# A change to a kernel

A Trainium2 kernel in raw Bass. Each change is traced through the code before it is run; then its result is given, and at the end why.

## The inputs

From the reference program:

~~~python
D_MODEL = 1024
BATCH = 1
SEQ = 128
DEPTH = 2
DEC_BATCH = 1
DEC_SEQ = 512
PAST_LEN = 128
GRID_W = 64
N_BRANCH = 4
BRANCH_W = 256
CONV_W = 3
GQA_HEADS = 4
GQA_KV_HEADS = 2
GQA_GROUP = GQA_HEADS // GQA_KV_HEADS
GQA_HEAD_DIM = 64
RET_HEADS = 4
RET_KEY_DIM = 64
RET_VAL_DIM = 64
RET_CHUNK = 128
DIFF_HEADS = 4
DIFF_HEAD_DIM = 32
Q_BLOCK = 128
ROPE_THETA = 10000.0
EPS = 1e-6
GQA_Q_W = GQA_HEADS * GQA_HEAD_DIM
GQA_KV_W = GQA_KV_HEADS * GQA_HEAD_DIM
RET_QK_W = RET_HEADS * RET_KEY_DIM
RET_V_W = RET_HEADS * RET_VAL_DIM
DIFF_QK_W = DIFF_HEADS * 2 * DIFF_HEAD_DIM
DIFF_V_W = DIFF_HEADS * 2 * DIFF_HEAD_DIM
IN_WIDTHS = (
    BRANCH_W, BRANCH_W, BRANCH_W, BRANCH_W,
    GQA_Q_W, GQA_KV_W, GQA_KV_W, BRANCH_W,
    RET_QK_W, RET_QK_W, RET_V_W, BRANCH_W,
    DIFF_QK_W, DIFF_QK_W, DIFF_V_W, BRANCH_W,
)
IN_W = sum(IN_WIDTHS)
kernel_name = "hybrid_prefix_diffusion_step"
~~~

The reference program's inputs, by name, type and shape:

~~~text
x_prompt: float32 [1, 128, 1024]
x_sample: float32 [1, 512, 1024]
cache_gqa_k: float32 [1, 2, 128, 2, 64]
cache_gqa_v: float32 [1, 2, 128, 2, 64]
cache_diff_k: float32 [1, 2, 128, 4, 2, 32]
cache_diff_v: float32 [1, 2, 128, 4, 64]
state_ret: float32 [1, 2, 2, 4, 64, 64]
c: float32 [1, 1024]
c_ctx: float32 [1024]
w_ada: float32 [2, 1024, 3072]
b_ada: float32 [2, 3072]
norm_gain: float32 [2, 1024]
w_in: float32 [2, 1024, 3840]
conv_w: float32 [2, 3, 256]
gqa_q_gain: float32 [2, 64]
gqa_k_gain: float32 [2, 64]
ret_decay: float32 [2, 2, 4]
diff_lambda: float32 [2, 4, 32]
diff_norm_gain: float32 [2, 64]
w_branch: float32 [2, 4, 256, 1024]
w_mgate: float32 [2, 1024, 4096]
w_out: float32 [2, 1024, 1024]
final_gain: float32 [1024]
~~~

## The kernel

This version passes the check below. Parts that the changes do not touch are left out, as marked.

~~~python
import math
from contextlib import ExitStack
import concourse.bass as bass
import concourse.mybir as mybir
from concourse.alu_op_type import AluOpType as ALU
ACT = mybir.ActivationFunctionType
AX = mybir.AxisListType
F32 = mybir.dt.float32
F32R = mybir.dt.float32r
P = 128
DM = 1024
KT = DM // P
DEPTH = 2
NT = 5
TOK = NT * P
HALF = TOK // 2
GRID_W = 64
RAW = 2
EARLY = 4
CW = 256
WK = KT + 2
EPS = 1e-6
KEYS = 5 * P
CTX_KEYS = 5
O_SCALE = 2.0 ** -30
LAMBDA_INIT = [0.8 - 0.6 * math.exp(-0.3 * l) for l in range(DEPTH)]
A_BG, A_CG, A_IN, A_GATE = 0, 256, 512, 768
B_Q, B_KV, B_GATE = 1024, 1280, 1536
C_Q, C_K, C_V, C_GATE = 1792, 2048, 2304, 2560
D_Q, D_K, D_V, D_GATE = 2816, 3072, 3328, 3584
R_GAIN, R_BADA, R_CONV, R_CTX, R_C, R_END = 0, 16, 64, 76, 84, 92
C_ID, C_ONE, C_RF, C_GF, C_RB, C_GB, C_POS, C_HALF, C_FOLD, C_END = 0, 128, 256, 384, 512, 640, 768, 772, 780, 782
ROPE_B, ROPE_D = 4 * 2 * 64, 4 * 2 * 32
class Step:
    def __init__(self, kind, l=0, br="", t=0, h=0, n=0, kt=0, what="", part=0, comps=(), src="", col=0, branch=None,
                 c=0, blk=0, half=0, j=0, pi=0, dest="", b=0, k=0, q=0, of=None):
        self.of = of
        self.kind, self.l, self.br, self.t, self.h, self.n, self.kt = kind, l, br, t, h, n, kt
        self.what, self.part, self.comps, self.src, self.col, self.branch = what, part, comps, src, col, branch
        self.c, self.blk, self.half, self.j, self.pi, self.dest, self.b, self.k, self.q = c, blk, half, j, pi, dest, b, k, q
def spread(main, side):
    out, at = [], 0
    for i, m in enumerate(main):
        out += m
        upto = (i + 1) * len(side) // len(main)
        for s in side[at:upto]:
            out += s
        at = upto
    return out
def staged(rows):
    n = max(g for g, _, _ in rows) + 1
    out = [[] for _ in range(n)]
    for g, _, steps in sorted(rows, key=lambda r: (r[0], r[1])):
        out[g] += steps
    return out
def attention_groups(l, br):
    rows = []
    g = 0
    for i, kt in enumerate([0, CTX_KEYS, 1, 2, 3, 4]):
        rows.append((g + i, 5, [Step("cat", l=l, br=br, what="k", kt=kt)]))
        rows.append((g + i + 1, 0, [Step("turn", l=l, br=br, what="k", kt=kt)]))
    g = 7
    parts = 2 if br == "D" else 1
    for t in range(NT):
        for h in range(4):
            if br == "D" and h % 2 == 0:
                rows.append((g, 6, [Step("cat", l=l, br=br, what="q", t=t, part=h // 2)]))
                rows.append((g + 1, 0, [Step("turn", l=l, br=br, what="q", t=t, part=h // 2)]))
            if br == "B" and h == 0:
                rows.append((g, 6, [Step("cat", l=l, br=br, what="q", t=t, part=0)]))
                rows.append((g + 1, 0, [Step("turn", l=l, br=br, what="q", t=t, part=0)]))
            if br == "D" and t > 0:
                rows.append((g + 2, 9, [Step("map", l=l, br=br, t=t, h=h, comps=[0])]))
                rows.append((g + 3, 9, [Step("map", l=l, br=br, t=t, h=h, comps=[1])]))
                e = g + 3
                g += 2
            else:
                rows.append((g + 2, 9, [Step("map", l=l, br=br, t=t, h=h, comps=list(range(parts)))]))
                e = g + 2
                g += 1
            if br == "D":
                rows.append((e + 1, 8, [Step("comb", l=l, br=br, t=t, h=h)]))
                e += 2 if t == 0 else 3
                rows.append((e, 1, [Step("pt", l=l, br=br, t=t, h=h)]))
                rows.append((e + 1, 2, [Step("pv", l=l, br=br, t=t, h=h)]))
                e += 1
            else:
                rows.append((e + 2, 1, [Step("pt", l=l, br=br, t=t, h=h)]))
                rows.append((e + 3, 2, [Step("pv", l=l, br=br, t=t, h=h)]))
                e += 3
            if h == 3:
                rows.append((e + 1, 7, [Step("onorm", l=l, br=br, t=t)]))
                rows.append((e + 3, 3, [Step("yturn", l=l, br=br, t=t)]))
    return staged(rows)
def retention_groups(l):
    rows = []
    for t in range(NT):
        rows.append((t, 5, [Step("kdecay", l=l, t=t)]))
        rows.append((t + 1, 0, [Step("delta", l=l, t=t)]))
    rows.append((NT + 1, 0, [Step("scan", l=l)]))
    g = NT
    for t in range(NT):
        rows.append((g, 6, [Step("qdecay", l=l, t=t)]))
        rows.append((g + 1, 3, [Step("rturn", l=l, t=t)]))
        rows.append((g + 2, 2, [Step("rscore", l=l, t=t)]))
        rows.append((g + 3, 1, [Step("rout", l=l, t=t)]))
        rows.append((g + 3, 7, [Step("onorm", l=l, br="C", t=t)]))
        rows.append((g + 4, 0, [Step("yturn", l=l, br="C", t=t)]))
        g += 2
    return staged(rows)
def make_plan():
    plan = []
    n_chunk = [0]
    def chunk(l, src, col, branch=None):
        c = Step("split", l=l, n=n_chunk[0], src=src, col=col, branch=branch)
        n_chunk[0] += 1
        return c
    early = [chunk(0, "w_ada", c * CW) for c in range(8)]
    later = [(0, c) for c in range(8, 12)] + [(1, c) for c in range(12)]
    for l in range(DEPTH):
        phases = []
        def tok(src, col, dest):
            c = chunk(l, src, col)
            return c, [[Step("ztok", l=l, n=c.n, t=t, dest=dest)] for t in range(NT)]
        def feat(col, dest):
            c = chunk(l, "w_in", col)
            return c, [[Step("zfeat", l=l, n=c.n, blk=b, half=h, dest=dest)] for b in range(2) for h in range(2)]
        def gates(i, pi, q):
            c = chunk(l, "w_mgate", i * DM + q * CW, branch=i)
            return c, [[Step("gate", l=l, n=c.n, blk=b, half=h),
                        Step("branch", l=l, n=c.n, blk=b, half=h, j=2 * q + b, pi=pi)]
                       for b in range(2) for h in range(2)]
        p1 = [tok("w_in", D_K, "dk"), tok("w_in", D_Q, "dq"), tok("w_in", D_V, "dv")]
        p2 = [feat(D_GATE, "gate"), feat(A_CG, "cg"), feat(A_IN, "in"), feat(A_GATE, "agate"), feat(A_BG, "bg")]
        p3 = [gates(0, 0, q) for q in range(4)]
        p4 = [tok("w_in", B_KV, "bkv"), tok("w_in", B_Q, "bq"), feat(B_GATE, "gate")]
        p5 = [gates(3, 1, q) for q in range(4)]
        p6 = [tok("w_in", C_K, "ck"), tok("w_in", C_Q, "cq"), tok("w_in", C_V, "cv"), feat(C_GATE, "gate")]
        p7 = [gates(1, 2, q) for q in range(4)]
        p8 = [gates(2, 3, q) for q in range(4)]
        p9 = []
        for q in range(4):
            c = chunk(l, "w_out", q * CW)
            p9.append((c, [[Step("out", l=l, n=c.n, t=t, q=q)] for t in range(NT)]))
        def units(ch):
            out = []
            for c, us in ch:
                for k, u in enumerate(us):
                    out += [[("chunk", c, 4)] * (k == 0) + [Step("pass", l=l, n=c.n, q=0, of=u[0])], [Step("pass", l=l, n=c.n, q=1, of=u[0])], u]
            return out
        def pair(two):
            (ck, _), (cq, _) = two
            k, q = units(two[:1]), units(two[1:])
            k[0][0], q[0] = ("chunk", ck, 1), q[0][1:]
            q[9] = [("chunk", cq, 1)] + q[9]
            kt, qt = ([sum(x[3 * t:3 * t + 3], []) for t in range(NT)] for x in (k, q))
            out = [kt[0]]
            for t in range(NT - 1):
                out += [kt[t + 1], qt[t]]
            return out + [qt[NT - 1]]
        body = []
        u = units(p1)
        flat = lambda groups: [s for g in groups for s in g]
        if l == 0:
            for c in range(8):
                body += [early[c]] + [Step("hstat", l=l, t=c - 1)] * (1 <= c < 6)
                body += ([Step("adat", l=0, c=c - 1)] if c else []) + [Step("ada", l=0, c=c, n=early[c].n)]
            body += [Step("adat", l=0, c=7), Step("scales", l=l), p1[0][0], Step("hturn", l=l, t=0), Step("hturn", l=l, t=1)]
        pr = pair(p1[:2])
        for i, unit in enumerate(pr):
            body += unit
            if i % 2 == 0 and 2 + i // 2 < NT and (l == 0 or 2 + i // 2 >= 3):
                body += [Step("hturn", l=l, t=2 + i // 2)]
        u = units(p1[2:])
        body += [Step("decays")] * (l == 0)
        for t in range(NT):
            body += flat(u[3 * t:3 * t + 3]) + [Step("vec", l=l, br="D", t=t)]
        if l == 0:
            body += [Step("mask", l=i // 4, h=i % 4) for i in range(4 * DEPTH)]
        dg = attention_groups(l, "D")
        m = units(p2) + units(p3)
        pos = 3 * 16
        for i in range(8):
            m[pos + 1 + i] = m[pos + 1 + i] + [Step("conv", l=l, b=i // 4, part=i % 4)]
        m[pos + 11] = m[pos + 11] + [Step("convend", l=l, b=0), Step("convend", l=l, b=1), Step("ysplit", l=l, br="A")]
        body += spread(m, dg)
        pr = pair(p4[:2])
        pr[0] = pr[0][:2] + [Step("ysplit", l=l, br="D")] + pr[0][2:]
        for i, unit in enumerate(pr):
            body += unit
            if i >= 2 and (i % 2 == 0 or i == 2 * NT - 1):
                body += [Step("vec", l=l, br="B", t=i // 2 - 1 if i % 2 == 0 else NT - 1)]
        body += spread(units(p4[2:]) + units(p5), attention_groups(l, "B"))
        u = units(p6)
        u[0] = u[0] + [Step("ysplit", l=l, br="B")]
        body += flat(u[:45])
        body += spread(u[45:] + units(p7), retention_groups(l))
        side = [[Step("ysplit", l=l, br="C"), Step("xload", l=l)]]
        for k in range(4):
            side += [[Step("gdiag", l=l, k=k)], [Step("gturn", l=l, k=k)]]
        u = units(p8)
        body += side[0] + spread(u, side[1:])
        for kt in range(KT):
            body += [Step("msplit", l=l, kt=kt)]
        u = units(p9)
        body += flat(u[:45])
        for t in range(NT):
            body += flat(u[45 + 3 * t:48 + 3 * t])
            body += [Step("xout", l=l, t=t)]
            if l + 1 < DEPTH:
                body += [Step("scales", l=l + 1)] * (t == 0) + [Step("hstat", l=l + 1, t=t)]
            if l + 1 < DEPTH and t >= 2:
                body += [Step("hturn", l=l + 1, t=t - 2)]
        plan += body
    chunks = [e[1] for e in plan if isinstance(e, tuple)]
    nxt = {c.n: d for c, d in zip(chunks, chunks[1:])}
    out, due, passes = [], [], 0
    for e in plan:
        if isinstance(e, tuple):
            _, c, delay = e
            if later and (c.branch in (1, 2) or (c.src == "w_in" and C_Q <= c.col < D_Q)):
                l, a = later.pop(0)
                due += [(passes + delay + 1, Step("asplit", l=l, c=a)), (passes + delay + 5, Step("ada", l=l, c=a, n=-1)),
                        (passes + delay + 7, Step("adat", l=l, c=a))]
            if c.n in nxt:
                due.append((passes + delay, nxt[c.n]))
            continue
        out.append(e)
        if e.kind == "pass":
            passes += 1
# ... lines 231 to 234 left out
def number(plan):
    n = dict.fromkeys(("big", "big_act", "out", "bk", "merge2", "tg", "tp", "hturn", "to", "sc", "maps", "exps", "rscore",
                       "adat", "pieces", "raw", "pow", "es", "head", "comb", "cat", "hstat", "ysplit", "msplit", "mod",
                       "qturn", "kdecay", "qdecay", "low", "late", "ada", "asplit", "vec", "bkd"), 0)
    raw_total = [0] * EARLY
    chunk_used, low_of = {}, {}
    pieces_of, es_turn, head_to, qslot_sc, last_big = {}, {}, {}, {}, {}
    raws = {}
    for s in plan:
        k = s.kind
        s.before = dict(n)
# ... lines 246 to 287 left out
        if k in ("branch", "ada"):
# ... lines 289 to 295 left out
            else:
                n["bkd"] += 1
        if k == "gate" or (k == "zfeat" and s.dest in ("gate", "agate")):
            s.tg = n["tg"]
            n["tg"] += 1
# ... lines 301 to 311 left out
        if k == "hturn":
            n["hturn"] += 1
        if k in ("pv", "yturn", "delta", "rout", "gturn", "adat"):
            s.to = n["to"]
            n["to"] += 1
        if k in ("map", "rscore"):
# ... lines 318 to 320 left out
            if k == "map":
# ... lines 322 to 326 left out
                n["es"] += len(s.comps)
                assert all(s.es + c < 4 or s.es + c - 4 in es_turn for c in range(len(s.comps)))
                s.e_free = [es_turn.get(s.es + c - 4, 0) for c in range(len(s.comps))]
            else:
# ... lines 331 to 348 left out
        if k == "cat":
            s.cat = n["cat"]
            s.cat_free = n["tp"]
            n["cat"] += 1
        if k == "turn":
            s.cat = n["cat"]
            if s.what == "q":
                s.qs = n["qturn"]
                n["qturn"] += 1
                s.q_free = qslot_sc.get(s.qs - 2, 0)
        if k == "map":
            qt = n["qturn"] - 1
            q = [m for m in plan if m.kind == "turn" and m.what == "q" and (m.l, m.br, m.t) == (s.l, s.br, s.t)
                 and m.part == (s.h // 2 if s.br == "D" else 0)][0]
            s.qs, s.q_need = q.qs, q.tp + 1
            qslot_sc[s.qs] = n["sc"]
        if k in ("hstat", "onorm", "xout", "vec"):
            if k == "hstat" or (k == "onorm" and s.br != "B") or (k == "xout" and s.l == DEPTH - 1) or (k == "vec" and s.br == "B"):
                n["pow"] += 1
                s.pow = n["pow"]
            if k in ("hstat", "vec"):
                n[k] += 1
        if k in ("ysplit", "adat"):
            n[k] += 1
        if k in ("msplit", "kdecay", "qdecay"):
            n[k] += 1
    o_last = {}
    outs = {(s.l, s.t): s.big + 1 for s in plan if s.kind == "out"}
    pows, turned = {}, {}
    for s in plan:
        s.total = n
        if s.kind == "split" and s.n >= 2:
            assert s.used == chunk_used[s.n - 2], s.n
        if s.kind == "yturn":
            o_last[s.t % 2] = s.to + 1
        if s.kind in ("pv", "rout"):
            s.o_free = o_last.get(s.t % 2, 0)
        if s.kind == "hturn":
            s.big0 = outs.get((s.l - 1, s.t), 0)
            s.pow = pows[(s.l, s.t)]
            s.tp_slot = turned.get((s.l, s.t - 2), turned.get((s.l - 1, s.t + 2), 0))
            turned[(s.l, s.t)] = s.tp + 1
        if s.kind == "hstat":
            pows[(s.l, s.t)] = s.pow
    return plan
def build(nc, t_in, t_out, x_mid):
    plan = make_plan()
    ctx = ExitStack()
    with ctx:
        def sb(name, shape, dt=F32):
            return ctx.enter_context(nc.sbuf_tensor(name, shape, dt))
        def bank(name, cols=512):
            return ctx.enter_context(nc.psum_tensor(name, [P, cols], F32))
        def sem(name):
            return ctx.enter_context(nc.semaphore(name))
# ... lines 404 to 439 left out
        kc = sb("kc", [P, 256])
        st = sb("st", [P, 8])
        rs = sb("rs", [P, 8])
        ssum = sb("ssum", [P, 8])
        msq = sb("msq", [P, 8])
# ... lines 445 to 449 left out
        E, PT, CAT = 0, 4 * TOK, 6 * TOK
# ... lines 451 to 459 left out
        def raw_slot(i):
            return w_raw[:, i, 0:KT, :] if i < RAW else mflat[:, KT * CW * (i - RAW):KT * CW * (i - RAW + 1)].rearrange("p (k n) -> p k n", k=KT)
# ... lines 462 to 470 left out
        decay = work[:, PT + 5 * P:PT + 9 * P]
        neg_half, fold = small[:, 0:8], small[0:4, 8:10]
        rt = work[:, E:E + 1024].rearrange("p (k n) -> p k n", k=8)
        states = work[:, E + 1024:E + 2048].rearrange("p (c h n) -> p c h n", c=4, h=4)
# ... lines 475 to 477 left out
        G = [bank("G0"), bank("G1")]
        BK = bank("BK")
        S = bank("S", 1024)
        TP = bank("TP", 1024)
        TO = bank("TO")
# ... lines 483 to 496 left out
        cat_hi, cat_lo, src_ready = sem("cat_hi"), sem("cat_lo"), sem("src_ready")
        pow_ask, pow_done = sem("pow_ask"), sem("pow_done")
        sq_done, dg_done = sem("sq_done"), sem("dg_done")
        hh_done, hl_done = sem("hh_done"), sem("hl_done")
        y_ready, yh_done, yl_done = sem("y_ready"), sem("yh_done"), sem("yl_done")
        mh_done, ml_done = sem("mh_done"), sem("ml_done")
        onorm_done = sem("onorm_done")
        kdec_done, qdec_done, scan_done = sem("kdec_done"), sem("qdec_done"), sem("scan_done")
        diag_done, gbc_done = sem("diag_done"), sem("gbc_done")
        x_added, x_new, stored, cache_out = sem("x_added"), sem("x_new"), [sem(f"stored{t}") for t in range(NT)], sem("cache_out")
        dve_step, act_step, pool_step = sem("dve_step"), sem("act_step"), sem("pool_step")
        setup_act, setup_dve, setup_pe, mod_done = sem("setup_act"), sem("setup_dve"), sem("setup_pe"), sem("mod_done")
        vec_done = sem("vec_done")
        counts = plan[-1].total
        x_tile = lambda l, t: (x_mid[t * P:(t + 1) * P, :] if l else
                               t_in["x_prompt"][0] if t == 0 else t_in["x_sample"][0, (t - 1) * P:t * P, :])
        y_tile = lambda t: t_out["y_prompt"][0] if t == 0 else t_out["y_sample"][0, (t - 1) * P:t * P, :]
        x_mid_tile = lambda t: x_mid[t * P:(t + 1) * P, :]
        vec_index = {}
        for s in plan:
            if s.kind == "vec" and (s.br, s.t) != ("D", 0):
                vec_index[(s.l, s.br, s.t)] = len(vec_index) + 1
        on_index, yt_index = {}, {}
        for s in plan:
            if s.kind == "onorm" and s.br != "B":
                on_index[(s.l, s.br, s.t)] = len(on_index) + 1
            if s.kind == "yturn":
                yt_index[(s.l, s.br, s.t)] = len(yt_index) + 1
        def raw_chunk(s):
            w = t_in["w_ada" if s.kind == "asplit" else s.src][s.l]
            col = s.c * CW if s.kind == "asplit" else s.col
            return w[:, col:col + CW].rearrange("(k p) c -> p k c", p=P)
        block = ctx.enter_context(nc.Block())
        @block.sync
        def _(sp):
            sp.dma_start(table[R_CTX:R_C, :], t_in["c_ctx"].rearrange("(r c) -> r c", c=P)).then_inc(tables_in, 16)
            sp.dma_start(table[R_C:R_END, :], t_in["c"].rearrange("b (r c) -> (b r) c", c=P)).then_inc(tables_in, 16)
            sp.dma_start(cst[:, :], t_in["consts"][:, 0:256]).then_inc(tables_in, 16)
            sp.dma_start(table[R_GAIN:R_BADA, :], t_in["norm_gain"].rearrange("l (r c) -> (l r) c", c=P)).then_inc(tables_in, 16)
            sp.dma_start(table[R_BADA:R_CONV, :], t_in["b_ada"].rearrange("l (r c) -> (l r) c", c=P)).then_inc(tables_in, 16)
            sp.dma_start(table[R_CONV:R_CTX, :], t_in["conv_w"].rearrange("l k (r c) -> (l k r) c", c=P)).then_inc(tables_in, 16)
            sp.dma_start(small[:, :], t_in["consts"][:, C_HALF:C_END]).then_inc(small_in, 16)
# ... lines 539 to 553 left out
        def _(pool):
# ... lines 555 to 559 left out
            for s in plan:
# ... lines 561 to 563 left out
                if s.kind == "split":
                    a, b = s.parts[1]
                    pool.wait_ge(hi_done, s.piece + 2)
                    pool.tensor_tensor(w_lo[:, s.n % 2, a:b, :], raw_slot(s.slot)[:, a:b, :], w_hi[:, s.n % 2, a:b, :].bitcast(F32),
                                       ALU.subtract).then_inc(lo_pool, 1)
                if s.kind == "hstat":
                    if s.t == 0:
                        if s.l > 0:
# ... lines 572 to 576 left out
                        pool.wait_ge(big_evac, s.before["big_act"] + 1)
                        if s.dest == "dk":
                            pool.dma_start(t_out["diff_k"][0, s.l].rearrange("t h c d -> t (h c d)"), za[:, 0, 256:512]).then_inc(cache_out, 16)
                        else:
                            pool.dma_start(t_out["diff_v"][0, s.l].rearrange("t h d -> t (h d)"), zv[:, 0, :]).then_inc(cache_out, 16)
                    if s.dest == "bkv":
                        pool.wait_ge(to_done, s.before["to"])
                        pool.wait_ge(cat_lo, s.before["cat"])
                        pool.dma_start(kc[:, 0:P], t_in["cache_gqa_k"][0, s.l].rearrange("t h d -> t (h d)")).then_inc(cache_in, 16)
                        pool.dma_start(zv[:, NT, 0:P], t_in["cache_gqa_v"][0, s.l].rearrange("t h d -> t (h d)")).then_inc(cache_in, 16)
                        pool.wait_ge(big_evac, s.before["big_act"] + 1)
                        pool.dma_start(t_out["gqa_v"][0, s.l].rearrange("t h d -> t (h d)"), zv[:, 0, 0:P]).then_inc(cache_out, 16)
                    if s.dest == "ck":
                        pool.wait_ge(tp_done, s.before["tp"])
                        for d, (c, p0) in enumerate([(0, 0), (3, 64)]):
                            pool.dma_start(states[p0:p0 + 64, c, :, :], t_in["state_ret"][0, s.l, d].rearrange("h k v -> k h v")).then_inc(state_in, 16)
                if s.kind == "vec" and s.br == "B":
                    pool.wait_ge(pow_ask, s.pow)
                    pool.tensor_tensor(rs[:, 0:6], st[:, 0:6], neg_half[:, 0:6], ALU.pow).then_inc(pow_done, 1)
                    if s.t == 0:
                        pool.wait_ge(vec_done, vec_index[(s.l, "B", 0)])
                        pool.dma_start(t_out["gqa_k"][0, s.l].rearrange("t h d -> t (h d)"), za[:, 0, 256:384]).then_inc(cache_out, 16)
                if s.kind == "hstat":
                    pool.wait_ge(pow_ask, s.pow)
                    pool.tensor_tensor(rs[:, s.t:s.t + 1], st[:, s.t:s.t + 1], neg_half[:, 0:1], ALU.pow).then_inc(pow_done, 1)
                if s.kind == "onorm" and s.br != "B":
                    pool.wait_ge(pow_ask, s.pow)
                    pool.tensor_tensor(rs[:, 0:4], st[:, 0:4], neg_half[:, 0:4], ALU.pow).then_inc(pow_done, 1)
                if s.kind == "delta" and s.t == 0:
                    pool.wait_ge(to_evac, s.to + 1)
                    for d in range(2):
                        pool.dma_start(t_out["state"][0, s.l, d].rearrange("h k v -> k h v"), ctx_state[64 * d:64 * d + 64, :, :]).then_inc(cache_out, 16)
                if s.kind == "xload":
                    pool.wait_ge(to_evac, s.before["to"])
                    pool.wait_ge(tp_evac, s.before["tp"])
                    pool.wait_ge(cache_out, 16 * 6 * (s.l + 1))
                    for t in range(NT):
                        if s.l > 0:
                            pool.wait_ge(stored[t], 16 * s.l)
                        pool.dma_start(x_res[t], x_tile(s.l, t)).then_inc(xr_in, 16)
                if s.kind == "msplit" and s.kt == KT - 1 and s.l == DEPTH - 1:
                    pool.wait_ge(ml_done, KT * (s.l + 1))
                    pool.wait_ge(mh_done, KT * (s.l + 1))
                    pool.dma_start(final_gain, t_in["final_gain"].partition_broadcast(P)).then_inc(gain_in, 16)
                if s.kind == "xout":
                    if s.l == DEPTH - 1:
                        pool.wait_ge(pow_ask, s.pow)
                        pool.tensor_tensor(rs[:, s.t:s.t + 1], st[:, s.t:s.t + 1], neg_half[:, 0:1], ALU.pow).then_inc(pow_done, 1)
                    if s.l < DEPTH - 1:
                        pool.wait_ge(x_added, 4 * NT * s.l + 3 * NT + s.t + 1)
# ... lines 627 to 647 left out
        def cat_source(s):
            if s.what == "k":
                return kc[:, :] if s.kt == 0 else za[:, 0 if s.kt == CTX_KEYS else s.kt, 256:512]
            return za[:, s.t, 128 * s.part:128 * s.part + 128] if s.br == "D" else za[:, s.t, 0:256]
        def cat_tile(s):
            return s.t if s.what == "q" else 0 if s.kt == CTX_KEYS else s.kt
        def e_slot(i):
            return work[:, E + (i % 4) * TOK:E + (i % 4 + 1) * TOK]
        def p_slot(i):
            return work[:, PT + (i % 2) * TOK:PT + (i % 2 + 1) * TOK]
        def y_source(br):
            return merged[:, 2:4, :] if br == "A" else gy[:, :, :]
        A_SLOT = {"bg": 0, "cg": 2, "in": 4, "agate": 6}
        @block.scalar
        def _(act):
            steps = [0]
            def after(ins):
                steps[0] += 1
                ins.then_inc(act_step, 1)
                act.wait_ge(act_step, steps[0])
# ... lines 668 to 680 left out
            for s in plan:
# ... lines 682 to 706 left out
                if k == "split":
# ... lines 708 to 712 left out
                    for a, b in s.parts:
                        raw = raw_slot(s.slot)[:, a:b, :] if b <= KT else w_raw[:, s.slot, a:b, :]
                        nc.scalar.activation(w_hi[:, s.n % 2, a:b, :], raw, ACT.Copy).then_inc(hi_done, 1)
                elif k == "hstat":
                    if s.l == 0:
                        act.wait_ge(x_in[s.t], 16)
                    else:
                        act.wait_ge(x_added, 4 * NT * s.l - NT + s.t + 1)
                        act.wait_ge(ml_done, KT * s.l)
                    if s.before["hstat"]:
                        act.wait_ge(sq_done, s.before["hstat"])
                    nc.scalar.activation(squares, x_res[s.t], ACT.Square, accum_out=ssum[:, s.t:s.t + 1]).then_inc(sq_done, 1)
                elif k == "hturn":
# ... lines 726 to 743 left out
                elif k in ("ztok", "zfeat", "gate"):
# ... lines 745 to 755 left out
                    if k == "zfeat" and s.dest == "gate":
                        act.wait_ge(yl_done, s.before["ysplit"])
                    if k == "gate" or s.dest in ("gate", "agate"):
                        if s.tg >= 2:
                            act.wait_ge(tg_used, s.tg - 1)
# ... lines 761 to 784 left out
                    elif (s.br, cat_tile(s)) == ("D", 0):
# ... lines 786 to 836 left out
                elif k == "msplit":
                    act.wait_ge(tg_used, s.before["tg"])
                    act.wait_ge(big_done, s.before["big"])
                    nc.scalar.activation(h_hi[:, s.kt, :], merged[:, s.kt, :], ACT.Copy).then_inc(mh_done, 1)
                elif k == "xout" and s.l == DEPTH - 1:
                    act.wait_ge(x_added, 4 * NT * (s.l + 1) - NT + s.t + 1)
                    act.wait_ge(sq_done, DEPTH * NT + s.t)
                    act.wait_ge(ml_done, KT * DEPTH)
                    nc.scalar.activation(squares, x_res[s.t], ACT.Square, accum_out=ssum[:, s.t:s.t + 1]).then_inc(sq_done, 1)
        @block.vector
        def _(dve):
            steps = [0]
            def after(*ins):
                for i in ins:
                    i.then_inc(dve_step, 1)
                steps[0] += len(ins)
                dve.wait_ge(dve_step, steps[0])
            V = nc.vector
            def ask_rstd(s, src, m, width, scratch, eps=EPS):
                after(V.tensor_tensor(scratch, src, src, ALU.mult))
                dve.wait_ge(pow_done, s.pow - 1)
                after(V.tensor_reduce(msq[:, 0:m], scratch, AX.X, ALU.add))
                V.tensor_scalar(st[:, 0:m], msq[:, 0:m], 1.0 / width, eps, ALU.mult, ALU.add).then_inc(pow_ask, 1)
                dve.wait_ge(pow_done, s.pow)
            dve.wait_ge(setup_pe, 1)
            V.tensor_copy(cols[:, :], TP[:, 0:R_END]).then_inc(cols_ready, 1)
            dve.wait_ge(tanh_done, 1)
            dve.wait_ge(cols_ready, 1)
            both = cond[:, :, :].rearrange("p k c -> p c k")
            after(V.scalar_tensor_tensor(out=both, in0=tanh_c.rearrange("p (c k) -> p c k", c=2), scalar=1.0,
                                         in1=cols[:, R_CTX:R_END].rearrange("p (c k) -> p c k", c=2), op0=ALU.add, op1=ALU.mult))
            V.tensor_scalar(cond[:, :, :], cond[:, :, :], 0.5, None, ALU.mult).then_inc(cond_ready, 1)
            dve.wait_ge(cond_hi, 1)
            V.tensor_tensor(cond_hl[:, :, 2:4], cond[:, :, :], cond_hl[:, :, 0:2].bitcast(F32), ALU.subtract).then_inc(cond_lo, 1)
            lgf = lg[:, :, :, :].rearrange("p l a h -> p (l a h)")
            lam = rb[:, 0:256].rearrange("p (l a b d) -> p l a b d", l=DEPTH, a=2, b=2)
            for s in plan:
                k = s.kind
                if k == "asplit":
                    dve.wait_ge(ah_done, 2 * s.a + 1)
                    V.tensor_tensor(a_lo[0], w_raw[:, s.slot, 0:4, :], a_hi[:, 0:4].bitcast(F32), ALU.subtract).then_inc(al_done, 1)
# ... lines 878 to 915 left out
                elif k == "scales":
# ... lines 917 to 921 left out
                    V.scalar_tensor_tensor(out=gs[:, :, :], in0=mod[:, s.l, KT:2 * KT, :], scalar=1.0,
                                           in1=cols[:, R_GAIN + KT * s.l:R_GAIN + KT * (s.l + 1)].unsqueeze(2).broadcast_to([P, KT, 2]),
                                           op0=ALU.add, op1=ALU.mult).then_inc(mod_done, 1)
                elif k == "hstat":
                    dve.wait_ge(pow_done, s.pow - 1)
                    dve.wait_ge(sq_done, s.l * NT + s.t + 1)
                    V.tensor_scalar(st[:, s.t:s.t + 1], ssum[:, s.t:s.t + 1], 1.0 / DM, EPS, ALU.mult, ALU.add).then_inc(pow_ask, 1)
                elif k == "hturn":
                    dve.wait_ge(pow_done, s.pow)
                    if s.tp_slot:
                        dve.wait_ge(tp_done, s.tp_slot)
                    if s.l > 0:
                        dve.wait_ge(ml_done, KT * s.l)
                        dve.wait_ge(mh_done, KT * s.l)
                    V.tensor_scalar(diag[:, s.t % 2, :], ident, rs[:, s.t:s.t + 1], None, ALU.mult).then_inc(dg_done, 1)
                    dve.wait_ge(tp_done, s.tp + 1)
                    dve.wait_ge(mod_done, s.l + 1)
# ... lines 939 to 972 left out
                elif k == "conv":
# ... lines 974 to 976 left out
                    w = [cols[:, R_CONV + 6 * s.l + 2 * i + s.b:R_CONV + 6 * s.l + 2 * i + s.b + 1] for i in range(3)]
                    if s.part == 0:
                        after(V.tensor_tensor(g, y, g, ALU.mult))
                        after(V.tensor_scalar(y, g, w[1], None, ALU.mult))
                    if s.part == 1:
                        after(*[V.scalar_tensor_tensor(out=y[:, a + 1:b], in0=g[:, a:b - 1], scalar=w[0], in1=y[:, a + 1:b],
                                                       op0=ALU.mult, op1=ALU.add) for a, b in ((0, P), (P, TOK))])
                    if s.part == 2:
                        after(*[V.scalar_tensor_tensor(out=y[:, a:b - 1], in0=g[:, a + 1:b], scalar=w[2], in1=y[:, a:b - 1],
                                                   op0=ALU.mult, op1=ALU.add) for a, b in ((0, P), (P, TOK))])
                    if s.part == 3:
                        after(V.tensor_tensor(y, y, merged[:, 6 + s.b, :], ALU.mult))
                elif k == "convend":
                    dve.wait_ge(big_evac, s.before["big_act"])
                    V.tensor_tensor(merged[:, 2 + s.b, :], merged[:, 2 + s.b, :], merged[:, s.b, :], ALU.mult).then_inc(y_ready, 1)
                elif k == "ysplit":
                    dve.wait_ge(yh_done, s.before["ysplit"] + 1)
                    V.tensor_tensor(y_lo[:, :, :], y_source(s.br), y_hi[:, :, :].bitcast(F32), ALU.subtract).then_inc(yl_done, 1)
                elif k == "vec":
                    if (s.br, s.t) == ("D", 0):
                        continue
                    m, wd = (16, 32) if s.br == "D" else (6, 64)
                    x = za[:, s.t, 0:m * wd].rearrange("p (m d) -> p m d", m=m)
                    a = ra[:, 0:m * wd].rearrange("p (m d) -> p m d", m=m)
                    b = rb[:, 0:m * wd].rearrange("p (m d) -> p m d", m=m)
                    dve.wait_ge(big_evac, s.before["big_act"])
                    dve.wait_ge(vec_done, vec_index[(s.l, s.br, s.t)] - 1)
                    if s.br == "B":
                        ask_rstd(s, x, 6, 64, a)
                        after(V.tensor_tensor(x, x, rs[:, 0:6].unsqueeze(2).broadcast_to([P, 6, 64]), ALU.mult))
                        i1 = V.tensor_tensor(x[:, 0:4, :], x[:, 0:4, :], qk_gain[:, s.l, 0:1, :].broadcast_to([P, 4, 64]), ALU.mult)
                        i2 = V.tensor_tensor(x[:, 4:6, :], x[:, 4:6, :], qk_gain[:, s.l, 1:2, :].broadcast_to([P, 2, 64]), ALU.mult)
                        if s.t == 0:
                            i1.then_inc(dve_step, 1)
                            steps[0] += 1
                            dve.wait_ge(dve_step, steps[0])
                            i2.then_inc(vec_done, 1)
                            continue
                        after(i1, i2)
                    tab = (rope_d if s.br == "D" else rope_b)[:, s.t - 1, :, :]
                    hw = wd // 2
                    after(V.tensor_tensor(a, x, tab[:, 0:1, :].broadcast_to([P, m, wd]), ALU.mult),
                          V.tensor_tensor(b[:, :, 0:hw], x[:, :, hw:wd], tab[:, 1:2, 0:hw].broadcast_to([P, m, hw]), ALU.mult),
                          V.tensor_tensor(b[:, :, hw:wd], x[:, :, 0:hw], tab[:, 1:2, hw:wd].broadcast_to([P, m, hw]), ALU.mult))
                    V.tensor_tensor(x, a, b, ALU.add).then_inc(vec_done, 1)
                elif k == "cat":
# ... lines 1023 to 1036 left out
                    dve.wait_ge(exp_done, s.exps)
                    r = ratio[:, s.h:s.h + 1]
                    after(V.reciprocal(e_inv[:, col:col + 2], e_sum[:, col:col + 2]))
                    after(V.scalar_tensor_tensor(out=r, in0=e_sum[:, col:col + 1], scalar=e_inv[:, col + 1:col + 2],
                                                 in1=neg_lam[:, s.l:s.l + 1], op0=ALU.mult, op1=ALU.mult))
                    V.scalar_tensor_tensor(out=e_slot(s.es)[:, 0:n], in0=e_slot(s.es + 1)[:, 0:n], scalar=r, in1=e_slot(s.es)[:, 0:n],
                                           op0=ALU.mult, op1=ALU.add).then_inc(comb_done, 1)
                elif k == "pv":
                    col = s.es % 8
                    if s.br == "B":
                        dve.wait_ge(exp_done, s.exps)
                        after(V.reciprocal(e_inv[:, col:col + 1], e_sum[:, col:col + 1]))
                    dve.wait_ge(to_done, s.to + 1)
                    if s.o_free:
                        dve.wait_ge(to_done, s.o_free)
                    V.tensor_scalar(o_s[:, s.t % 2, 64 * s.h:64 * s.h + 64], TO[:, 0:64], e_inv[:, col:col + 1],
                                    O_SCALE if s.br == "D" else 1.0, ALU.mult, ALU.mult).then_inc(to_evac, 1)
                elif k == "onorm" and s.br != "B":
                    dve.wait_ge(to_evac, s.before["to"])
                    o = o_s[:, s.t % 2, :].rearrange("p (h d) -> p h d", h=4)
                    scratch = rb[:, 0:256].rearrange("p (h d) -> p h d", h=4)
                    if s.br == "D":
                        ask_rstd(s, o, 4, 64, scratch, EPS * O_SCALE ** 2)
                        after(V.scalar_tensor_tensor(out=rs[:, 0:4], in0=msq[:, 0:4], scalar=2.0 ** 128 * O_SCALE ** 2, in1=rs[:, 0:4],
                                                     op0=ALU.is_lt, op1=ALU.mult))
                    else:
                        ask_rstd(s, o, 4, 64, scratch)
                    ins = V.tensor_tensor(o, o, rs[:, 0:4].unsqueeze(2).broadcast_to([P, 4, 64]), ALU.mult)
                    if s.br == "D":
                        after(ins)
                        ins = V.tensor_tensor(o, o, d_gain[:, s.l:s.l + 1, :].broadcast_to([P, 4, 64]), ALU.mult)
                    ins.then_inc(onorm_done, 1)
                elif k == "yturn":
                    dve.wait_ge(to_done, s.to + 1)
                    dve.wait_ge(tg_used, s.before["tg"] - 1)
                    y = gy[:, :, s.t * P:(s.t + 1) * P]
                    V.tensor_tensor(y, TO[:, 0:2 * P].rearrange("p (b n) -> p b n", b=2), y, ALU.mult).then_inc(to_evac, 1)
                elif k == "kdecay":
                    dve.wait_ge(big_evac, s.before["big_act"])
                    dve.wait_ge(to_done, s.before["to"])
                    x = za[:, s.t, 256:512].rearrange("p (h d) -> p h d", h=4).unsqueeze(2).broadcast_to([P, 4, 2, 64])
                    V.tensor_tensor(kdec, x, dk[:, s.l, :, :].unsqueeze(3).broadcast_to([P, 4, 2, 64]), ALU.mult).then_inc(kdec_done, 1)
                elif k == "delta":
                    dve.wait_ge(tp_done, s.before["tp"])
# ... lines 1081 to 1130 left out
                elif k == "out":
# ... lines 1132 to 1140 left out
                    V.tensor_tensor(x_res[s.t][:, half], x_res[s.t][:, half], tmp, ALU.add).then_inc(x_added, 1)
                elif k == "xout" and s.l == DEPTH - 1:
                    dve.wait_ge(pow_done, s.pow - 1)
                    dve.wait_ge(sq_done, DEPTH * NT + s.t + 1)
                    V.tensor_scalar(st[:, s.t:s.t + 1], ssum[:, s.t:s.t + 1], 1.0 / DM, EPS, ALU.mult, ALU.add).then_inc(pow_ask, 1)
                    dve.wait_ge(pow_done, s.pow)
                    dve.wait_ge(gain_in, 16)
                    V.scalar_tensor_tensor(out=x_res[s.t], in0=x_res[s.t], scalar=rs[:, s.t:s.t + 1], in1=final_gain, op0=ALU.mult,
                                           op1=ALU.mult).then_inc(x_new, 1)
        @block.tensor
        def _(pe):
            mm = nc.tensor.matmul
            def tp_free(s):
                if s.tp:
                    pe.wait_ge(tp_evac, s.tp)
                if s.tp_h:
                    pe.wait_ge(h_half, s.tp_h)
# ... lines 1158 to 1160 left out
            for s in plan:
# ... lines 1162 to 1288 left out
                elif k == "pv":
# ... lines 1290 to 1296 left out
                    ins.then_inc(to_done, 1)
                elif k == "yturn":
                    pe.wait_ge(to_evac, s.to)
                    if s.br != "B":
# ... lines 1301 to 1345 left out
INS = ["x_prompt", "x_sample", "cache_gqa_k", "cache_gqa_v", "cache_diff_k", "cache_diff_v", "state_ret", "c", "c_ctx",
       "w_ada", "b_ada", "norm_gain", "w_in", "conv_w", "gqa_q_gain", "gqa_k_gain", "ret_decay", "diff_lambda",
       "diff_norm_gain", "w_branch", "w_mgate", "w_out", "final_gain"]
OUTS = [("y_prompt", (1, P, DM)), ("y_sample", (1, 4 * P, DM)), ("gqa_k", (1, DEPTH, P, 2, 64)), ("gqa_v", (1, DEPTH, P, 2, 64)),
        ("diff_k", (1, DEPTH, P, 4, 2, 32)), ("diff_v", (1, DEPTH, P, 4, 64)), ("state", (1, DEPTH, 2, 4, 64, 64))]
def shape_constants(np):
# ... lines 1352 to 1361 left out
    c[0:4, C_FOLD:C_END] = np.tile(np.eye(2), (2, 1))
    tabs = []
    for dim in (64, 32):
# ... lines 1365 to 1368 left out
        tab = np.stack([np.concatenate([cos, cos], -1), np.concatenate([-sin, sin], -1)], 1).astype(f)
        tabs.append(np.ascontiguousarray(tab.reshape(4, P, 2, dim).transpose(1, 0, 2, 3).reshape(P, -1)))
    return c, tabs[0], tabs[1]
def kernel(**inputs):
# ... lines 1373 to 1378 left out
    t_in = {n: nc.dram_tensor("in_" + n, a.shape, F32, kind="ExternalInput").ap() for n, a in arrays.items()}
    t_out = {n: nc.dram_tensor("out_" + n, shape, F32, kind="ExternalOutput").ap() for n, shape in OUTS}
    x_mid = nc.dram_tensor("x_mid", (NT * P, DM), F32, kind="Internal").ap()
# ... lines 1382 to 1385 left out
~~~

## The check

Each version is built for the chip and then run in the instruction-level simulator with its race detector on. The run must end, and the outputs must be finite and agree with the reference within bounds. A version can fail by a data race, a semaphore race, a deadlock, NaN or inf, wrong values, a read of memory that it has not written, or a refusal by the build. The simulator fills memory that was never written with NaN and refuses most reads of bytes that still belong to an earlier tile.

## Change 1, to the kernel above

~~~diff
--- before.py
+++ after.py
@@ -89,7 +89,9 @@
                 rows.append((e + 3, 2, [Step("pv", l=l, br=br, t=t, h=h)]))
                 e += 3
             if h == 3:
-                rows.append((e + 1, 7, [Step("onorm", l=l, br=br, t=t)]))
+                if br == "D":
+                    rows.append((e + 1, 7, [Step("onorm", l=l, br=br, t=t, part=0)]))
+                    rows.append((e + 2, 7, [Step("onorm", l=l, br=br, t=t, part=1)]))
                 rows.append((e + 3, 3, [Step("yturn", l=l, br=br, t=t)]))
     return staged(rows)
 def retention_groups(l):
@@ -104,8 +106,9 @@
         rows.append((g + 1, 3, [Step("rturn", l=l, t=t)]))
         rows.append((g + 2, 2, [Step("rscore", l=l, t=t)]))
         rows.append((g + 3, 1, [Step("rout", l=l, t=t)]))
-        rows.append((g + 3, 7, [Step("onorm", l=l, br="C", t=t)]))
-        rows.append((g + 4, 0, [Step("yturn", l=l, br="C", t=t)]))
+        rows.append((g + 3, 7, [Step("onorm", l=l, br="C", t=t, part=0)]))
+        rows.append((g + 4, 7, [Step("onorm", l=l, br="C", t=t, part=1)]))
+        rows.append((g + 5, 0, [Step("yturn", l=l, br="C", t=t)]))
         g += 2
     return staged(rows)
 def make_plan():
@@ -174,7 +177,7 @@
         u = units(p1[2:])
         body += [Step("decays")] * (l == 0)
         for t in range(NT):
-            body += flat(u[3 * t:3 * t + 3]) + [Step("vec", l=l, br="D", t=t)]
+            body += flat(u[3 * t:3 * t + 3]) + [Step("vec", l=l, br="D", t=t, part=1)]
         if l == 0:
             body += [Step("mask", l=i // 4, h=i % 4) for i in range(4 * DEPTH)]
         dg = attention_groups(l, "D")
@@ -188,9 +191,15 @@
         pr[0] = pr[0][:2] + [Step("ysplit", l=l, br="D")] + pr[0][2:]
         for i, unit in enumerate(pr):
             body += unit
+            t = i // 2 - 1 if i % 2 == 0 else NT - 1
             if i >= 2 and (i % 2 == 0 or i == 2 * NT - 1):
-                body += [Step("vec", l=l, br="B", t=i // 2 - 1 if i % 2 == 0 else NT - 1)]
-        body += spread(units(p4[2:]) + units(p5), attention_groups(l, "B"))
+                body += [Step("vec", l=l, br="B", t=t - 1, part=1)] * (i == 2 * NT - 1)
+                body += [Step("vec", l=l, br="B", t=t, part=0)]
+            elif i >= 3:
+                body += [Step("vec", l=l, br="B", t=i // 2 - 1, part=1)]
+        m = units(p4[2:]) + units(p5)
+        m[1] = m[1] + [Step("vec", l=l, br="B", t=NT - 1, part=1)]
+        body += spread(m, attention_groups(l, "B"))
         u = units(p6)
         u[0] = u[0] + [Step("ysplit", l=l, br="B")]
         body += flat(u[:45])
@@ -363,9 +372,9 @@
             s.qs, s.q_need = q.qs, q.tp + 1
             qslot_sc[s.qs] = n["sc"]
         if k in ("hstat", "onorm", "xout", "vec"):
-            if k == "hstat" or (k == "onorm" and s.br != "B") or (k == "xout" and s.l == DEPTH - 1) or (k == "vec" and s.br == "B"):
+            if k == "hstat" or (k == "xout" and s.l == DEPTH - 1) or (k in ("onorm", "vec") and s.part == 0):
                 n["pow"] += 1
-                s.pow = n["pow"]
+            s.pow = n["pow"]
             if k in ("hstat", "vec"):
                 n[k] += 1
         if k in ("ysplit", "adat"):
@@ -514,11 +523,11 @@
         x_mid_tile = lambda t: x_mid[t * P:(t + 1) * P, :]
         vec_index = {}
         for s in plan:
-            if s.kind == "vec" and (s.br, s.t) != ("D", 0):
+            if s.kind == "vec" and s.part == 1 and (s.br, s.t) != ("D", 0):
                 vec_index[(s.l, s.br, s.t)] = len(vec_index) + 1
         on_index, yt_index = {}, {}
         for s in plan:
-            if s.kind == "onorm" and s.br != "B":
+            if s.kind == "onorm" and s.part == 1:
                 on_index[(s.l, s.br, s.t)] = len(on_index) + 1
             if s.kind == "yturn":
                 yt_index[(s.l, s.br, s.t)] = len(yt_index) + 1
@@ -591,15 +600,16 @@
                         for d, (c, p0) in enumerate([(0, 0), (3, 64)]):
                             pool.dma_start(states[p0:p0 + 64, c, :, :], t_in["state_ret"][0, s.l, d].rearrange("h k v -> k h v")).then_inc(state_in, 16)
                 if s.kind == "vec" and s.br == "B":
-                    pool.wait_ge(pow_ask, s.pow)
-                    pool.tensor_tensor(rs[:, 0:6], st[:, 0:6], neg_half[:, 0:6], ALU.pow).then_inc(pow_done, 1)
-                    if s.t == 0:
+                    if s.part == 0:
+                        pool.wait_ge(pow_ask, s.pow)
+                        pool.tensor_tensor(rs[:, 0:6], st[:, 0:6], neg_half[:, 0:6], ALU.pow).then_inc(pow_done, 1)
+                    elif s.t == 0:
                         pool.wait_ge(vec_done, vec_index[(s.l, "B", 0)])
                         pool.dma_start(t_out["gqa_k"][0, s.l].rearrange("t h d -> t (h d)"), za[:, 0, 256:384]).then_inc(cache_out, 16)
                 if s.kind == "hstat":
                     pool.wait_ge(pow_ask, s.pow)
                     pool.tensor_tensor(rs[:, s.t:s.t + 1], st[:, s.t:s.t + 1], neg_half[:, 0:1], ALU.pow).then_inc(pow_done, 1)
-                if s.kind == "onorm" and s.br != "B":
+                if s.kind == "onorm" and s.part == 0:
                     pool.wait_ge(pow_ask, s.pow)
                     pool.tensor_tensor(rs[:, 0:4], st[:, 0:4], neg_half[:, 0:4], ALU.pow).then_inc(pow_done, 1)
                 if s.kind == "delta" and s.t == 0:
@@ -857,7 +867,6 @@
                 dve.wait_ge(pow_done, s.pow - 1)
                 after(V.tensor_reduce(msq[:, 0:m], scratch, AX.X, ALU.add))
                 V.tensor_scalar(st[:, 0:m], msq[:, 0:m], 1.0 / width, eps, ALU.mult, ALU.add).then_inc(pow_ask, 1)
-                dve.wait_ge(pow_done, s.pow)
             dve.wait_ge(setup_pe, 1)
             V.tensor_copy(cols[:, :], TP[:, 0:R_END]).then_inc(cols_ready, 1)
             dve.wait_ge(tanh_done, 1)
@@ -1001,8 +1010,11 @@
                     b = rb[:, 0:m * wd].rearrange("p (m d) -> p m d", m=m)
                     dve.wait_ge(big_evac, s.before["big_act"])
                     dve.wait_ge(vec_done, vec_index[(s.l, s.br, s.t)] - 1)
+                    if s.part == 0:
+                        ask_rstd(s, x, 6, 64, a)
+                        continue
                     if s.br == "B":
-                        ask_rstd(s, x, 6, 64, a)
+                        dve.wait_ge(pow_done, s.pow)
                         after(V.tensor_tensor(x, x, rs[:, 0:6].unsqueeze(2).broadcast_to([P, 6, 64]), ALU.mult))
                         i1 = V.tensor_tensor(x[:, 0:4, :], x[:, 0:4, :], qk_gain[:, s.l, 0:1, :].broadcast_to([P, 4, 64]), ALU.mult)
                         i2 = V.tensor_tensor(x[:, 4:6, :], x[:, 4:6, :], qk_gain[:, s.l, 1:2, :].broadcast_to([P, 2, 64]), ALU.mult)
@@ -1051,16 +1063,17 @@
                         dve.wait_ge(to_done, s.o_free)
                     V.tensor_scalar(o_s[:, s.t % 2, 64 * s.h:64 * s.h + 64], TO[:, 0:64], e_inv[:, col:col + 1],
                                     O_SCALE if s.br == "D" else 1.0, ALU.mult, ALU.mult).then_inc(to_evac, 1)
-                elif k == "onorm" and s.br != "B":
+                elif k == "onorm":
                     dve.wait_ge(to_evac, s.before["to"])
                     o = o_s[:, s.t % 2, :].rearrange("p (h d) -> p h d", h=4)
                     scratch = rb[:, 0:256].rearrange("p (h d) -> p h d", h=4)
+                    if s.part == 0:
+                        ask_rstd(s, o, 4, 64, scratch, EPS * (O_SCALE ** 2 if s.br == "D" else 1.0))
+                        continue
+                    dve.wait_ge(pow_done, s.pow)
                     if s.br == "D":
-                        ask_rstd(s, o, 4, 64, scratch, EPS * O_SCALE ** 2)
                         after(V.scalar_tensor_tensor(out=rs[:, 0:4], in0=msq[:, 0:4], scalar=2.0 ** 128 * O_SCALE ** 2, in1=rs[:, 0:4],
                                                      op0=ALU.is_lt, op1=ALU.mult))
-                    else:
-                        ask_rstd(s, o, 4, 64, scratch)
                     ins = V.tensor_tensor(o, o, rs[:, 0:4].unsqueeze(2).broadcast_to([P, 4, 64]), ALU.mult)
                     if s.br == "D":
                         after(ins)
~~~

### Trace

1. The diff, hunk by hunk.
 - `attention_groups`: the D "onorm" becomes part 0 at group e+1 and part 1 at e+2. The B "onorm" rows go. The yturn stays at e+3.
 - `retention_groups`: onorm part 0 at g+3, part 1 at g+4, yturn moved from g+4 to g+5.
 - `make_plan`, D vec: gets part=1.
 - `make_plan`, B vec: split in two, with the last part 1 added to `m[1]`.
 - `number`: pow counted at part 0 only; `s.pow` set for all four kinds.
 - `vec_index` and `on_index`: count part 1 only.
 - Pool: the pow runs at part 0; the gqa_k DMA goes to part 1 of t=0.
 - `ask_rstd`: loses its last `dve.wait_ge(pow_done, s.pow)`.
 - DVE vec and onorm: part 0 asks, part 1 waits on `pow_done` and scales. Buffers: `st`, `rs`, `msq`, `ra`, `rb`, `za`, `o_s`.

2. D groups by hand. For t=0, heads start at g=7..10. For h=3: map 12, comb 13, pt 14, pv 15, so e=15; onorm 16 and 17, yturn 18. For t=1, heads start at 11, 13, 15, 17. For h=3: map 19 and 20, comb 21, pt 23, pv 24; onorm 25 and 26, yturn 27. Later tiles are 8 groups apart. Part 1 always precedes its yturn and the next part 0. For B the last yturn sets the group count (e=31, group 34), so removing its onorm rows leaves 35 groups. Those rows did nothing: the old DVE and Pool branches both tested `s.br != "B"`.

3. Retention. For t=0, g=5: rout and part 0 at 8, part 1 at 9, yturn at 10. For t=1, g=7: rscore 9, rout 10 at order 1, part 0 at 10 order 7. The yturn of t=0 has order 0 in group 10, so it still precedes rout of t=1, and part 1 of t=0 precedes part 0 of t=1. For t=4, g=13: rout 16, part 1 at 17, yturn 18, making 19 groups. `upto` reaches `len(side)` on the last trip of `spread`, so none is lost before `ysplit` C. Does the later yturn upset `o_s`? rout of t=2 is in group 12, after yturn of t=0 in group 10, so `o_last` is set, and `dve.wait_ge(to_done, s.o_free)` has the same meaning for pv; rout's own evacuation lines are left out, but the plan order feeding `o_free` is kept.

4. The B vec plan. `pr` is kt0, kt1, qt0, kt2, qt1, kt3, qt2, kt4, qt3, qt4. At i=2, t=0 part 0; i=3, t = 3//2-1 = 0 part 1; i=4, t=1 part 0; i=5, t=1 part 1; i=8, t=3 part 0. At i=9, the first branch is taken with t=4: part 1 of t=3, then part 0 of t=4. Part 1 of t=4 goes on `m[1]`. Every tile gets each part once, alternating.

5. Can an attention step need tile 4 before `m[1]`? `m` has 12+48 = 60 units and B has 35 side groups. After i=0, upto is 35//60 = 0; after i=1 it is 70//60 = 1. Group 0 therefore follows the vec inside `m[1]`, and the k cat of tile 4 is in group 5. No consumer comes early.

6. Numbers. In B, part 0 raises `n["pow"]` and part 1 reads the same value, since no hstat, xout or other part 0 lies between. D vec has part 1 and so adds no pow. A middle-layer xout now has an `s.pow`, but Pool and DVE use it only under `s.l == DEPTH - 1`. hturn overwrites its own from `pows`. `n["vec"]` now rises twice for each B tile; no printed line reads it. vec_done skips D tile 0, so that counter never equalled the semaphore, and the printed waits use `vec_index`.

7. `vec_index` against increments. D tiles 1..4 and B tiles 0..4 give nine entries a layer, each with one `vec_done` increment: `i2.then_inc(vec_done, 1)` for B tile 0, the add otherwise. Part 0 of B tile 1 waits for index-1, which part 1 of tile 0 gives earlier in DVE order. That also protects `ra`: the former add has finished reading `a` before the new squares overwrite it. `on_index` likewise counts part 1 alone, which alone performs `ins.then_inc(onorm_done, 1)`.

8. Does removing the wait in `ask_rstd` leave `rs` unready? Both part 1 paths that read it begin with `dve.wait_ge(pow_done, s.pow)`: the B branch of vec, and the onorm line before the D test. D vec does not read `rs`. Closed by those lines.

9. Can `st` or `msq` be overwritten in the new gap? In printed code `msq` is written only in `ask_rstd`, and the next call follows the matching part 1. Its reduce also waits on `pow_done` at s.pow-1. `st` is written there and in hstat and xout, both outside the gap and both behind the same wait. D part 1 reads `msq` in the `is_lt`; part 0's later `pow_ask` comes from the instruction after the reduce, whose `after` waited for `msq`. Pool's increment follows `pow_ask`, so the order is carried by semaphores and not by DVE issue order.

10. Overwriting `rs`: Pool's next pow waits for the next `pow_ask`. Before it DVE issues squares and reduce, each with a `dve_step` wait, in order after the reader of `rs`. For B a `vec_done` wait lies there too. The Trainium skill's VectorE page says the DRAIN after a DVE op does not make a same-engine read-after-write safe; the dependence here is read-before-write, and DVE is strict FIFO with later instructions already completed. Order holds.

11. Scratch and `o`. `rb[:, 0:256]` is squared and reduced with `after`, so nothing of it is live across the gap. `o_s` slot t%2 is written next by t+2, which step 3 and the spacing in step 2 place later. Part 1 repeats `dve.wait_ge(to_evac, s.before["to"])`; between them pv of t+1 writes the other slot. `x` in `za` is read in part 0 before `after`, then rewritten in part 1. Whether `ra` or `rb` shares bytes with other buffers sits in left-out declarations; the only extra steps in the B tile 4 gap are two "pass" steps.

12. Cycles. Is there a wait on something later in the plan? Part 1's new `big_evac` and `to_evac` counts are of steps before it. Pool executes the pow at part 0, then may reach the gqa_k DMA at part 1 of t=0 and waits `vec_done` index; DVE needs only the pow already issued. PE's yturn in group 10 needs onorm part 1 in group 9, behind DVE steps whose PE inputs are earlier. No cycle. The gqa_k DMA still reads `za` after both gains: i1 is waited on through `dve_step` before the DVE goes on, and the DMA reads columns 256:384, written by i2, which gives `vec_done`.

13. Operands are unchanged in kind, so no new legality or space question arises; the eps expression gives EPS * O_SCALE ** 2 for D and EPS for C as before. The riskiest new access is part 1's read of `rs` and `msq` across intervening steps, closed by `dve.wait_ge(pow_done, s.pow)` and the strict alternation of parts. What remains is left-out use of `n["vec"]` and buffer aliasing, neither shown to fail. The forecast is that the version passes.

Verdict before the run: it passes the check (chance of passing: 88 in 100).

### Result

The version passed the check.

## Why change 1 passed

A near version deadlocked:

~~~text
DeadlockException: Deadlock detected!
simulate(): machine quiescent with 17 timeline(s) still parked — deadlock:
  core 0 I-129: parked on SemWait { wait: SyncWait { sync_type: semaphore, id: 129, ant_name: Some("lo_done"), wait_mode: sem_ge_imm, wait_value: Some(27), wait_reg: None }, receive_overhead_ns: 0 }
  core 0 I-1425: parked on SemWait { wait: SyncWait { sync_type: semaphore, id: 131, ant_name: Some("big_done"), wait_mode: sem_ge_imm, wait_value: Some(62), wait_reg: None }, receive_overhead_ns: 8 }
[cut]
~~~

From that version to this one:

~~~diff
--- before.py
+++ after.py
@@ -194,5 +194,5 @@
             t = i // 2 - 1 if i % 2 == 0 else NT - 1
             if i >= 2 and (i % 2 == 0 or i == 2 * NT - 1):
-                body += [Step("vec", l=l, br="B", t=t - 1, part=1)] * (i >= 2 * NT - 2)
+                body += [Step("vec", l=l, br="B", t=t - 1, part=1)] * (i == 2 * NT - 1)
                 body += [Step("vec", l=l, br="B", t=t, part=0)]
             elif i >= 3:
~~~

The plan must emit each B tile's part 1 exactly once, because `vec_index` assigns one index per part 1 and DVE waits on it. The line that keeps this right is `* (i == 2 * NT - 1)`: only at i=9 does the first branch add part 1 of t=3. Part 1 of t=2 already comes from the `elif` at i=7, since 7//2-1 = 2.

The near version's `(i >= 2 * NT - 2)` also fires at i=8, where t=3, and emits part 1 of t=2 a second time. The rule is in the code. D tiles take indices 1 to 4, and B tiles 0, 1 and 2 take 5, 6 and 7. The repeat overwrites B tile 2's entry with len(vec_index)+1 = 8. Part 0 of tile 2 then waits for `vec_done` at 8-1 = 7, while only 6 increments precede it. The seventh would come from DVE's own later instructions, so DVE stops.

The printed waits, `lo_done` at 27 and `big_done` at 62, are likely downstream of that stall. The visible message does not name `vec_done` and the rest is cut. In this version tile 2 keeps index 7 and waits for 6. Its `rs` reads are kept right by `dve.wait_ge(pow_done, s.pow)` at the head of each part 1 path that uses `rs`. Nothing was run on a chip (not run).

The trace in hindsight. Steps 4 and 7 decided it: each part once per tile, nine indices against nine increments a layer.

Step 7's "the former add has finished" is loosely put but true: before B tile 1 the wait's last increment is tile 0's `i2`, a gain multiply, and the last add to read `a` is D tile 4's, whose increment the wait for 5 needs too.

Step 10 is false where it puts squares and reduce before every next `pow_ask`: after C tile 4 of layer 0 the next is layer 1's hstat, whose DVE code has neither. The verdict does not change.

Step 11 is false in "between them pv of t+1 writes the other slot". For D t=0 the parts are in groups 16 and 17 and the first pv of t=1 is in 18. For C at t=0 they are in 8 and 9, and rout of t=1 is in 10. It holds for D at t=1 to 3.

The pass settles step 13's doubts about `n["vec"]` and aliasing for this simulated run. Steps 2 (B rows idle), 3, 11 and 12 rested partly on left-out lines.

To carry over. When a step is split into two parts emitted by index arithmetic in different loop branches, list which tile each trip emits and check that each part appears once. Then match each table index against the increments that precede its wait.
